# A change to a kernel

A Trainium2 kernel in raw Bass. Each change is traced through the code before it is run; then its result is given, and at the end why.

## The inputs

From the reference program:

~~~python
D_MODEL = 2048
BATCH = 1
SEQ = 256
DEPTH = 2
N_A_LAYERS = max(DEPTH // 2, 1)
N_B_LAYERS = DEPTH - N_A_LAYERS
SSM_EXPAND = 2
D_INNER = SSM_EXPAND * D_MODEL
SSM_HEAD_DIM = 64
SSM_HEADS = D_INNER // SSM_HEAD_DIM
SSM_GROUPS = 8
D_STATE = 128
D_CONV = 4
CHUNK = 128
GN = SSM_GROUPS * D_STATE
CONV_DIM = D_INNER + 2 * GN
D_IN_PROJ = D_INNER + CONV_DIM + SSM_HEADS
ATT_HEAD_DIM = 64
ATT_HEADS = D_MODEL // ATT_HEAD_DIM
KV_HEADS = 4
Q_PER_KV = ATT_HEADS // KV_HEADS
Q_WIDTH = ATT_HEADS * ATT_HEAD_DIM
KV_WIDTH = KV_HEADS * ATT_HEAD_DIM
WINDOW = 128
ROT_DIM = ATT_HEAD_DIM // 4
ROPE_THETA = 500000.0
ALPHA = (2.0 * DEPTH) ** 0.25
BETA = (8.0 * DEPTH) ** -0.25
EPS = 1e-5
DEPTH_2 = 1
N_MIXERS = 2
GRID_W = 64
NA_HEADS = 16
NA_HEAD_DIM = D_MODEL // NA_HEADS
WIN_H = 8
WIN_W = 16
ML_PROJ_FACTOR = 2
ML_INNER = ML_PROJ_FACTOR * D_MODEL
ML_HEADS = 4
ML_HEAD_DIM = ML_INNER // ML_HEADS
ML_QKV_BLOCK = 4
ML_CONV_K = 4
ML_CHUNK = 64
MLP_HIDDEN = 4 * D_MODEL
def setup_inputs(seed=0):
    out = dict(first_inputs(seed))
    for name, value in second_inputs(seed + 1).items():
        if name != "x":
            out[name + "_2"] = value
    return out
def setup_inputs(seed=0):
    import zlib
    import numpy as np
    out = dict(_drawn_inputs(seed))
    spreads = {}
    factors = {'a_conv_b': 5.252,
     'a_norm_w': 7.383,
     'kv_b': 8.0,
     'b_q_bias': 8.0,
     'b_sinks': 8.0,
     'norm_mix_2': 7.775,
     'norm_mlp_2': 9.415,
     'na_q_gain_2': 8.0,
     'na_k_gain_2': 8.0,
     'na_rel_bias_2': 2.903}
    for name, (base, spread) in spreads.items():
        noise = np.random.default_rng([zlib.crc32(name.encode()), seed]).standard_normal(out[name].shape)
        drawn = base * np.exp(spread * noise) if base else spread * noise
        out[name] = __import__('jax').numpy.asarray(drawn.astype(out[name].dtype))
    for name, factor in factors.items():
        out[name] = (out[name] * factor).astype(out[name].dtype)
    return out
~~~

## The kernel

This version passes the check below. Parts that the changes do not touch are left out, as marked.

~~~python
import numpy as np
import concourse.bass as bass
from concourse import mybir
from concourse.alu_op_type import AluOpType as ALU
from contextlib import ExitStack
F32 = mybir.dt.float32
F32R = mybir.dt.float32r
I32 = mybir.dt.int32
ACT = mybir.ActivationFunctionType
AX = mybir.AxisListType
P = 128
T = 256
D = 2048
# ... lines 14 to 18 left out
SPAN = 40
# ... lines 20 to 28 left out
def constants():
# ... lines 30 to 32 left out
    before = np.where(i[None, :] <= i[:, None], 0.0, NEG)
# ... lines 34 to 38 left out
    c[:, 640:768] = np.where(i[None, :] > i[:, None], 0.0, NEG)
# ... lines 40 to 42 left out
NH, NL = 5, 8
PAUSES = {("ao", 0, 12): 1, ("ao", 0, 14): 1}
class Unit:
    def __init__(self, stage, n, src, first, nk, feat=False, apart=None):
        self.stage, self.n, self.src, self.first, self.nk, self.feat, self.apart = stage, n, src, first, nk, feat, apart
        self.rows = 4 if feat else 2
        self.tiles = nk // self.rows
def plan():
    units, slots = [], []
    def unit(*args, **kw):
        units.append(Unit(*args, **kw))
        return [(len(units) - 1, j) for j in range(units[-1].tiles)]
    def held_back(a, b, *others):
        for part in (a[:-2], b[:-2], a[-2:], b[-2:], *others):
            slots.extend(part)
# ... lines 58 to 60 left out
    def features(stage, n, src):
        return unit(stage, n, src, 4 * n, 16, feat=True)
# ... lines 63 to 65 left out
    held_back(*[unit("ao", n, "w_ao", 16 * n, 32, apart="end" if n == 3 else None) for n in range(4)])
    slots.extend(unit("kv", 0, "w_kv", 0, 16, apart="start"))
    for n in range(4):
        slots.extend(unit("q", n, "w_bi", 8 * n, 16))
    for n in range(8):
        slots.extend(features("gate", n, "w_gate"))
    held_back(*[unit("bo", n, "w_bo", 8 * n, 16, apart="end" if n == 3 else None) for n in range(4)])
    for n in range(3):
        slots.extend(unit("v2", n, "w_qkv", 8 * n, 16, apart=None if n else "start"))
    for n in range(4):
        slots.extend(unit("k2", n, "w_qkv", 32 + 16 * n, 16))
        slots.extend(unit("q2", n, "w_qkv", 40 + 16 * n, 16))
    slots.extend(unit("v2", 3, "w_qkv", 24, 16))
    held_back(*[unit("o", n, "w_o", 8 * n, 16) for n in range(4)])
    for half in range(2):
        for n in range(8):
            slots.extend(unit("w1", 8 * half + n, "w_1", 8 * (8 * half + n), 16))
        held_back(*[unit("w2", 4 * half + n, "w_2", 64 * half + 16 * n, 32, apart="end" if half and n == 3 else None) for n in range(4)])
    visits = []
    i = 0
    while i < len(slots):
        u, j = slots[i]
        n = units[u].tiles
        for _ in range(PAUSES.get((units[u].stage, units[u].n, j), 0)):
            visits.append((i, None, []))
        def some(t, parts, *of):
            return [(i + m, 2 * (j + m) + h, t, p) for m in of for h in range(2) for p in parts]
        if units[u].feat:
            if i == 0:
                products = [(i, h, b, p) for h in range(4) for p in range(3) for b in range(2)]
            else:
                products = [(i, 4 * j + h, b, p) for p in ((3, 2) if j % 2 == 0 or i < 8 else (2, 3)) for h in range(4) for b in range(2)]
            visits.append((i, None, products))
        elif units[u].apart == "start" and j == 0:
            third = some(0, [1], 2)
            visits.append((i, i + 3, some(0, [0], 0, 1) + some(0, [1], 0, 1) + some(0, [2], 0, 1)))
            lows = some(0, [2], 2, 3)
            visits.append((i, i + 3, some(0, [0], 2) + third[:1] + some(0, [0], 3) + lows[:1]))
            visits.append((i, i + 3, lows[1:] + third[1:]))
            visits.append((i, i + 4, some(1, [0], 0) + some(1, [1], 0) + some(1, [2], 0)))
            visits.append((i, i + 4, some(1, [0], 1) + some(1, [1], 1) + some(0, [1], 3) + some(1, [2], 1)))
            visits.append((i + 1, i + 5, some(1, [0], 2, 3) + some(1, [1], 2, 3)))
            visits.append((i + 2, i + 6, some(1, [2], 2, 3)))
            i += 3
# ... lines 110 to 116 stand in the diff
        else:
            visits.append((i, None, [(i, k, t, p) for k in (2 * j, 2 * j + 1) for t in range(2) for p in range(3)]))
        i += 1
    return units, slots, visits
def marks(units, slots, visits):
    last = {}
    for v, (_, _, products) in enumerate(visits):
        for m, (i, k, t, p) in enumerate(products):
# ... lines 125 to 140 stand in the diff
    sync, high, low = out[0]
    for z in (sync, high, low):
        z.extend([("x", 0, 1), ("w", 0, 0), ("x", 1, 3), ("w", 0, 1)])
    on = {"fetched": 1, "high": 1, "low": 1}
    def advance(orders, done, reach, limit=None):
        sync, high, low = orders
        while on["low"] < min(on["high"], limit or n):
            low.append(("w", on["low"], None))
            on["low"] += 1
        while on["fetched"] < min(n, reach):
            i = on["fetched"]
            if i in (2, 4, 6):
                for z in orders:
                    z.append(("x", 2 * i, 4))
            sync.append(("w", i, None))
            on["fetched"] += 1
            if i < done + NH:
                high.append(("w", i, None))
                on["high"] += 1
        while on["high"] < min(on["fetched"], done + NH):
            high.append(("w", on["high"], None))
            on["high"] += 1
    for i in range(1, 4):
        advance(out[0], 0, i + 1)
    done = 0
    for orders, (i, limit, _) in zip(out, visits):
        done = min(i, done + 2)
# ... lines 168 to 174 stand in the diff
ORDER = [(g, n) for g in range(GROUPS) for n in ("B", "C", "x0", "x1", "x2", "x3", "z0", "z1", "z2", "z3")]
def ended(stage, n, half=1):
    return AT[INDEX[stage, n], half]
def scan_at(g):
    return ended("in", ORDER.index((g, "x3")) // 2) + (8 if g else 11)
def quad_at(Q):
    return ended("q", 0) + 6 + 5 * Q
def turned_tiles():
    return [((0, 1), (0,)), ((2, 3), (0,)), ((4, 5, 6, 7), (0,)), ((0, 1), (1,)), ((2, 3), (1,)), ((4, 5), (1,)), ((6, 7), (1,)),
            ((8, 9), (0, 1)), ((10, 11), (0, 1)), ((12, 13), (0, 1)), ((14, 15), (0, 1))]
TURNED = turned_tiles()
TURNED_AT = {(k, t): n + 1 for n, (ks, ts) in enumerate(TURNED) for k in ks for t in ts}
SEMS = ("act", "dve",
        "second", "high", "low", "aside", "weights", "x_high", "x_low",
        "par", "cst", "wd", "wd_high", "wd_low", "cwb",
        "ones", "dt_raw", "dt_in", "dt_e", "dt_al", "dt", "dt_t", "dt_tok", "da", "cum_ps", "cum_sb", "decs", "cum_out", "cum_in",
        "part", "sum", "ev", "conv", "tanh", "made", "cb_ps", "cb", "x_turned", "x_stored", "x_loaded", "xc", "dec", "mm", "y_ps", "ysum", "gated", "sq", "ssum", "ms", "rr", "rr_ps", "yn",
        "y_high", "y_low",
        "xres", "x1_out", "x1_in", "gb", "kvb", "res", "centred", "ln_ps", "ln_ev", "ln_high", "ln_low", "affine", "cols", "pos", "rope",
        "kv", "krows", "kt_ps", "kt", "qb0", "qb1", "qadd", "roped", "qt_ps", "qt", "sc_ps", "sm", "es", "e_es", "ex", "pn", "p_turned", "p_stored0", "p_stored1", "p_loaded0", "p_loaded1", "o_ps", "ot",
        "gpart", "gsum", "g_tanh", "g_z", "g_high", "g_low",
        "squares", "r1", "r2", "v2", "zeros", "bias0", "bias1", "hsq", "hr", "hn", "kq_ps", "kq_t", "k_turned", "k_stored", "k_loaded", "s2_ps", "s2", "nm2", "ex2", "pn2", "p2_ps", "p2", "edges", "o2_ps",
        "o_high", "o_low", "x3r", "x3_ps", "x3_high", "x3_low",
        "relu", "h_turned", "h_stored", "h_loaded", "h_high", "h_low", "w2r", "out")
class Waits:
    def __init__(self, eng, own=None):
        self.eng, self.mine, self.seen, self.told = eng, own, {}, 0
    def wait_ge(self, sem, n):
        if self.seen.get(sem.name, 0) < n:
            self.eng.wait_ge(sem, n)
            self.seen[sem.name] = n
# ... lines 206 to 209 left out
class Side:
    def __init__(self):
        self.work = []
    def at(self, visit, steps):
        self.work.append([visit, steps])
# ... lines 215 to 225 left out
def build(nc, a):
    ctx = ExitStack()
    with ctx:
        S = {name: ctx.enter_context(nc.semaphore("s_" + name)) for name in SEMS}
# ... lines 230 to 234 left out
        class Region:
            def __init__(self, at, n):
                self.at, self.end = at, at + n
            def __call__(self, name, shape, dt=F32):
# ... lines 239 to 241 left out
                assert self.at <= self.end, (name, self.at, self.end)
                return t
        ps = ctx.enter_context(nc.psum_tensor("ps", [P, 8, 512], F32))
        ring = Region(0, 4096 * (NH + NL))
        whi = ring("whi", [P, NH, 1024], F32R)
# ... lines 247 to 249 left out
        XT, YT = ring.end, ring.end + 32768
        KEEP = YT + 65536
        RES = KEEP + 6400
# ... lines 253 to 261 left out
        res = Region(RES, 16384)("res", [P, 2, D])
# ... lines 263 to 361 left out
        r2 = small[:, 130:132]
# ... lines 363 to 367 left out
        def banks(u):
            return (0, 1) if u % 2 == 0 else (2, 3)
        def main_and_rest(u):
            b = banks(u)[0]
# ... lines 372 to 390 left out
        def halves(i):
            return [slice(0, 512), slice(512, 1024)] if i == 0 else [slice(0, 1024)]
# ... lines 393 to 404 left out
        def quad_spans():
            return (0, slice(0, P)), (1, slice(P, 384))
# ... lines 407 to 416 left out
        def sync_program(eng):
            w = Waits(eng)
            side = Side()
            def fetch(kind, i, n):
                if kind == "x":
                    k = slice(i, i + n)
                    eng.dma_start(xraw[:, k, :], a["xt"][:, k, :]).then_inc(s_x[chunk(i)], 16)
                    return
                c = halves(i)[n or 0]
                if i >= NL:
                    w.wait_ge(S["weights"], USED[i - NL])
                u, j = SLOTS[i]
                eng.dma_start(raw[:, i % NL, c], a[UNITS[u].src][UNITS[u].first + j, :, c]).then_inc(S["second"] if n else s_raw[i % NL], 16)
            def store(n, t):
                c = slice(512 * n, 512 * n + 512)
# ... lines 432 to 437 stand in the diff
                eng.dma_start(p_way[n, :, :], p_squares[pr][:, :]).then_inc(S[f"p_stored{pr}"], 16)
                yield 2
                w.wait_ge(S[f"p_stored{pr}"], 16 * (Q + 1))
                w.wait_ge(S["o_ps"], 2 * (Q - 1) + pr + 1)
                blocks = p_way[n, :, :].rearrange("(i b) (c x) -> c b i x", i=4, c=4)
                for c in range(4):
                    eng.dma_start(pts[pr][32 * c:32 * c + 32, :, :, :, :].rearrange("p i m k a -> p i (m k a)"), blocks[c]).then_inc(S[f"p_loaded{pr}"], 16)
                yield
            def turned_keys(n):
                w.wait_ge(S["k_turned"], n + 1)
                eng.dma_start(k_way[n, :, :], k_squares[:, :]).then_inc(S["k_stored"], 16)
# ... lines 449 to 454 left out
                yield
            def turned_hidden(U):
                w.wait_ge(S["h_turned"], U + 1)
                eng.dma_start(h_way[U, :, :], h_squares[:, :]).then_inc(S["h_stored"], 16)
                yield 3
                w.wait_ge(S["h_stored"], 16 * (U + 1))
                w.wait_ge(S["h_low"], U)
                blocks = h_way[U, :, :].rearrange("(i a) (c x) -> c a i x", i=4, c=4)
                for c in range(4):
                    eng.dma_start(h_rows[32 * c:32 * c + 32, :, :], blocks[c]).then_inc(S["h_loaded"], 16)
                yield
# ... lines 466 to 477 stand in the diff
                if v == 4:
                    eng.dma_start(par[:, :], a["par"]).then_inc(S["par"], 16)
                    eng.dma_start(cst[:, :], a["cst"]).then_inc(S["cst"], 16)
# ... lines 481 to 487 stand in the diff
                i = ASIDE[layer]
                w.wait_ge(S["high"], high_at(i))
                eng.tensor_tensor(wlo[:, i % NL, 0:512], raw[:, i % NL, 0:512], whi[:, i % NH, 0:512].bitcast(F32), ALU.subtract).then_inc(S["aside"], 1)
                for n in range(3):
                    at = 11 * layer + n
                    ks, _ = TURNED[n]
                    o = slice(ks[0], ks[-1] + 1), slice(0, P)
                    w.wait_ge(S["ln_high"], at + 1)
                    eng.tensor_tensor(xlo[:, o[0], o[1]], lnt[:, at % 4, 0:P * len(ks)].rearrange("p (k t) -> p k t", k=len(ks)),
                                      xhi[:, o[0], o[1]].bitcast(F32), ALU.subtract).then_inc(S["ln_low"], 1)
            eng.memset(ones[:, :], 1.0).then_inc(S["ones"], 1)
# ... lines 499 to 514 left out
            eng.dma_start(res[:, :, :], a["x"]).then_inc(S["xres"], 16)
# ... lines 516 to 526 left out
            for n in range(4):
                c = slice(512 * n, 512 * n + 512)
                for row in range(2):
                    eng.dma_start(x1_way[:, c].rearrange("(c t r) d -> r c t d", t=2, r=2)[row], res[64 * row:64 * row + 64, :, c]).then_inc(S["x1_out"], 16)
                w.wait_ge(S["x1_out"], 32 * (n + 1))
                eng.dma_start(res[:, :, c], x1_way[:, c].rearrange("(t p) d -> p t d", t=2)).then_inc(S["x1_in"], 16)
# ... lines 533 to 543 left out
        def scalar_program(eng):
# ... lines 545 to 551 left out
            def high(kind, i, n):
                if kind == "x":
                    k = slice(i, i + n)
# ... lines 555 to 559 left out
                if i >= NH:
                    w.wait_ge(S["weights"], USED[i - NH])
                copy(whi[:, i % NH, c], raw[:, i % NL, c]).then_inc(S["high"], 1)
# ... lines 563 to 573 left out
            def copy_others(u, out, columns=False):
                w.wait_ge(S["weights"], END[u, 0])
                w.wait_ge(S["weights"], END[u, 1])
# ... lines 577 to 580 left out
            def in_proj(n):
# ... lines 582 to 584 left out
                copy_others(INDEX["in", n], sums[:, n % 2, :, :]).then_inc(S["part"], 1)
# ... lines 586 to 633 left out
            def turned(layer, n):
# ... lines 635 to 637 left out
                buf, bank = lnt[:, at % 4, :], ps[:, 4 + at % 4, :]
# ... lines 639 to 644 left out
                for j, k in enumerate(ks):
                    scale, shift = (R("g0", k), R("b0", k)) if layer == 0 else (gm[:, k:k + 1], bm[:, k:k + 1])
                    last = act(ACT.Identity, buf[:, j * width:j * width + width], bank[:, j * width:j * width + width], scale=scale, bias=shift)
                last.then_inc(S["ln_ev"], 1)
# ... lines 649 to 651 left out
            def square(c):
                for t in range(2):
                    m = 2 * c + t
                    w.wait_ge(S["squares"], m)
                    act(ACT.Square, junk[:, :], res[:, t, 512 * (c % 4):512 * (c % 4) + 512], accum_out=sqs[:, t, c % 4:c % 4 + 1]).then_inc(S["squares"], 1)
# ... lines 657 to 671 left out
            def keys():
                yield 7
                for half in range(2):
                    w.wait_ge(S["kt_ps"], half + 1)
                    copy(kt[:, 2 * half:2 * half + 2, :], ps[:, 4 + half, :].rearrange("p (h t) -> p h t", h=2)).then_inc(S["kt"], 1)
                    yield
            def queries(g):
                w.wait_ge(S["sc_ps"], 8 * g)
                for half in range(2):
                    w.wait_ge(S["qt_ps"], 2 * g + half + 1)
                    copy(qT[:, 2 * half:2 * half + 2, :], ps[:, 4 + half, :].rearrange("p (j t) -> p j t", j=2), scale=0.125).then_inc(S["qt"], 1)
# ... lines 683 to 697 left out
            def gates(n):
# ... lines 699 to 701 left out
                copy_others(INDEX["gate", n], gate[:, n % 2, 0, :].rearrange("p (k t) -> p k t", k=2), columns=True).then_inc(S["gpart"], 1)
# ... lines 703 to 709 left out
            def values(n):
                u = INDEX["v2", n]
                w.wait_ge(S["r1"], 1)
                for t in range(2):
                    w.wait_ge(S["weights"], END[u, t])
                    act(ACT.Identity, v2[:, t, 512 * n:512 * n + 512], ps[:, banks(u)[t], :], scale=r1[:, t:t + 1]).then_inc(S["v2"], 1)
                yield
            def head_norm(m):
                u = INDEX[("k2", "q2")[m % 2], m // 2]
                yield
                w.wait_ge(S["squares"], 8)
                for t in range(2):
                    for h in range(4):
                        c = 4 * t + h
                        w.wait_ge(S["weights"], END[u, t])
                        w.wait_ge(S["hsq"], 8 * m + c)
                        act(ACT.Square, junk[:, 0:P], ps[:, banks(u)[t], h * P:h * P + P], accum_out=hs[:, c:c + 1]).then_inc(S["hsq"], 1)
# ... lines 727 to 732 left out
                for t in range(2):
                    for h in range(4):
                        c = 4 * t + h
                        act(ACT.Identity, kq[:, m % 2, t, h * P:h * P + P], ps[:, banks(u)[t], h * P:h * P + P], scale=hr[:, c:c + 1]).then_inc(S["hn"], 1)
                    yield 1 if t == 0 else 6 if m % 2 == 0 else 3
                w.wait_ge(S["s2_ps"], 4 * (m // 2))
                for half in range(2):
                    if m % 2 == 0:
                        w.wait_ge(S["r1"], 3)
                        w.wait_ge(S["k_loaded"], 64 * (m // 2 + 1))
                        act(ACT.Identity, kT2[:, :, half * P:half * P + P].rearrange("p h (i a) -> p h i a", i=4), k_rows[:, :, half, :, :].rearrange("p i h a -> p h i a"), scale=gqk).then_inc(S["kq_t"], 1)
                    else:
                        w.wait_ge(S["kq_ps"], m + half)
                        o = ps[:, 4 + half, :]
                        copy(qT2[:, 2 * half:2 * half + 2, :], o.rearrange("p (j t) -> p j t", j=2)).then_inc(S["kq_t"], 1)
            def near(n):
# ... lines 749 to 766 left out
                def part(m):
                    k = 4 * n + m
                    w.wait_ge(S["o2_ps"], 4 * n + m + 2)
                    both, hi, _ = parts_of_o(k)
# ... lines 771 to 776 left out
                part(0)
                yield
                part(2)
            def into_x(n):
                yield 3
                for half in range(2):
                    w.wait_ge(S["x3_ps"], 2 * n + half + 1)
                    for i in range(2):
                        k = 4 * n + 2 * half + i
                        act(ACT.Identity, xhi[:, k, :], ps[:, 4 + (2 * n + half) % 4, i * T:i * T + T], scale=R("mlp", k)).then_inc(S["x3_high"], 1)
# ... lines 787 to 790 left out
            def hidden(U):
                u = INDEX["w1", U]
                yield
                w.wait_ge(S["h_turned"], U)
                for t in range(2):
                    w.wait_ge(S["weights"], END[u, t])
                    act(ACT.Relu, rl[:, t, :], ps[:, banks(u)[t], :]).then_inc(S["relu"], 1)
                yield 9
                if U >= 8:
                    w.wait_ge(S["weights"], END[INDEX["w2", 3], 1])
# ... lines 801 to 832 left out
            side.rest(len(VISITS) - 1)
        def vector_program(eng):
# ... lines 835 to 843 left out
            def stt(out, x, s, op, y, op2):
                return eng.scalar_tensor_tensor(out, x, s, y, op, op2)
            def low(kind, i, n):
                if kind == "x":
                    k = slice(i, i + n)
# ... lines 849 to 851 left out
                c = slice(512, 1024) if i in ASIDE else halves(i)[n or 0]
                w.wait_ge(S["high"], high_at(i, n))
                tt(ALU.subtract, wlo[:, i % NL, c], raw[:, i % NL, c], whi[:, i % NH, c].bitcast(F32)).then_inc(S["low"], 1)
# ... lines 855 to 860 left out
            def better(out, t1, t2, q):
# ... lines 862 to 866 left out
                return stt(out, t1, 1.5, ALU.add, out, ALU.mult)
            def time_steps():
# ... lines 869 to 892 left out
                for n in range(7, 0, -1):
                    w.wait_ge(mine, q)
                    q = own(stt(p, p, 1.0 / (2 * n + 1), ALU.add, s2, ALU.mult))
# ... lines 896 to 898 left out
                q = own(stt(p, p, 1.0, ALU.add, s, ALU.mult))
                w.wait_ge(mine, q)
                stt(dt, p, 2.0, ALU.mult, mx, ALU.add).then_inc(S["dt"], 1)
# ... lines 902 to 916 left out
            def rope_tables():
# ... lines 918 to 936 left out
                for bits in (9, 21, 33):
                    cs.append(float(np.round(two_pi * 2.0 ** bits) / 2.0 ** bits))
                    two_pi -= cs[-1]
                cs.append(float(np.float32(two_pi)))
                x = ang
                for part, c in ((kh, cs[0]), (kh, cs[1]), (kl, cs[0]), (kh, cs[2]), (kl, cs[1]), (kl, cs[2]), (kh, cs[3])):
                    w.wait_ge(mine, q)
                    q = own(stt(r, part, -c, ALU.mult, x, ALU.add))
# ... lines 945 to 951 left out
                for n in range(1, 17):
                    fact.append(fact[-1] * n)
# ... lines 954 to 956 left out
                for n in (13, 11, 9, 7, 5, 3):
                    w.wait_ge(mine, qs)
                    qs = own(stt(sn, sn, (-1.0) ** ((n - 1) // 2) / fact[n], ALU.add, h2, ALU.mult))
                    w.wait_ge(mine, qc)
                    qc = own(stt(cn, cn, (-1.0) ** ((n + 1) // 2) / fact[n + 1], ALU.add, h2, ALU.mult))
                yield
                w.wait_ge(mine, qs)
                qs = own(stt(sn, sn, 1.0, ALU.add, r, ALU.mult))
                w.wait_ge(mine, qc)
                qc = own(stt(cn, cn, -0.5, ALU.add, h2, ALU.mult))
# ... lines 967 to 969 left out
                q = own(stt(sin.rearrange("p t f -> p (t f)"), sn, 2.0, ALU.mult, cn, ALU.mult))
# ... lines 971 to 991 left out
            def in_proj(n):
                yield 2 if n else 1
                w.wait_ge(S["part"], n + 1)
                add_parts(INDEX["in", n], sums[:, n % 2, :, :]).then_inc(S["sum"], 1)
                yield 2 if n else 3
                last = {}
                for s in (1, 2, 3):
                    for b in convs[n]:
                        t, _ = taps(*blocks_of[n][b])
# ... lines 1001 to 1003 left out
                        w.wait_ge(mine, last.get(b, 0))
                        i = stt(z[:, s:T], sums[:, n % 2, b, 0:T - s], t[3 - s], ALU.mult, z[:, s:T], ALU.add)
                        if s == 3:
                            i.then_inc(S["conv"], 1)
                        else:
                            last[b] = own(i)
# ... lines 1010 to 1012 left out
                for b, x in enumerate(blocks_of[n]):
# ... lines 1014 to 1016 left out
                    stt(z, th[:, b, :], 1.0, ALU.add, z, ALU.mult).then_inc(S["made"], 1)
            def scan(g):
# ... lines 1019 to 1028 left out
                for h in range(8):
                    if h in (4, 5):
# ... lines 1031 to 1034 left out
                        for half in range(2):
                            z = x_rows[:, t, :].rearrange("p (i j b) -> p i j b", i=4, j=4)[:, 2 * half:2 * half + 2, :, :]
                            out = xc[:, t, :].rearrange("p (j half i b) -> p half i j b", j=4, half=2, i=2)[:, half, :, :, :]
                            steps = dt_tok[:, t, 8 * g:8 * g + 8].rearrange("p (j half) -> p half j", half=2)[:, half, :]
# ... lines 1039 to 1047 left out
                for j in range(4):
                    stt(y2[:, j, :], X[:, j, :], R("d", 4 * g + j), ALU.mult, ps[:, 4 + j // 2, (j % 2) * T:(j % 2) * T + T], ALU.add).then_inc(S["ysum"], 1)
# ... lines 1050 to 1074 left out
                for j in range(4):
                    w.wait_ge(S["rr_ps"], g + 1)
                    w.wait_ge(S["gated"], 4 * g + j + 1)
                    stt(y2[:, j, :], y2[:, j, :], R("norm_w", 4 * g + j), ALU.mult, ps[:, 7, 0:T], ALU.mult).then_inc(S["yn"], 1)
# ... lines 1079 to 1087 left out
            def residual(layer, n, t):
                c = slice(512 * n, 512 * n + 512)
                u = INDEX[("ao", "bo")[layer], n]
# ... lines 1091 to 1094 left out
                w.wait_ge(S["weights"], END[u, t])
                stt(res[:, t, c], res[:, t, c], ALPHA, ALU.mult, ps[:, banks(u)[t], :], ALU.add).then_inc(S["res"], 1)
                w.wait_ge(S["res"], 8 * layer + 2 * n + t + 1)
                return own(eng.bn_stats(stats[:, t, n, :], res[:, t, c]))
# ... lines 1099 to 1114 left out
            def centre(c, t, q):
                r = slice(512 * c, 512 * c + 512)
                w.wait_ge(mine, q)
                ts2(res[:, t, r], res[:, t, r], mv[:, t, 0:1], ALU.subtract, rs[t], ALU.mult).then_inc(S["centred"], 1)
            def ln_low(layer, n):
                at = 11 * layer + n
                ks, tiles = TURNED[n]
                o = slice(ks[0], ks[-1] + 1), slice(tiles[0] * P, tiles[-1] * P + P)
# ... lines 1123 to 1131 left out
            def layer_norm(layer):
# ... lines 1133 to 1154 left out
                for c in range(4):
                    r = slice(512 * c, 512 * c + 512)
# ... lines 1157 to 1159 left out
                    for t in range(2):
                        w.wait_ge(S["centred"], 8 * layer + 8)
                        qs.append(own(tt(ALU.mult, res[:, t, r], res[:, t, r], lngb[:, 0, r])))
                    for t in range(2):
                        w.wait_ge(mine, qs[t])
                        tt(ALU.add, res[:, t, r], res[:, t, r], lngb[:, 1, r]).then_inc(S["affine"], 1)
                    yield
            def mean_square(part):
                w.wait_ge(S["squares"], part)
# ... lines 1169 to 1171 left out
            def scale_of_x2():
# ... lines 1173 to 1177 left out
                stt(r1m, r1, 1.0 / P, ALU.mult, r1, ALU.mult).then_inc(S["r1"], 1)
                stt(gqk, R("qg"), 128.0 ** -0.5, ALU.mult, R("kg"), ALU.mult).then_inc(S["r1"], 1)
                yield
            def scale_of_x3():
                yield 2
                q = guess(r2, rms, rt1, rt2, mean_square(16))
                yield
                q = own(better(r2, rt1, rt2, q))
                yield
                q = own(better(r2, rt1, rt2, q))
                q = own(better(r2, rt1, rt2, q))
                w.wait_ge(mine, q)
                tt(ALU.mult, r2, r2, r2).then_inc(S["r2"], 1)
            def keys():
                u = INDEX["kv", 0]
# ... lines 1193 to 1195 left out
                for t in range(2):
                    b = banks(u)[t]
                    w.wait_ge(S["weights"], END[u, t])
# ... lines 1199 to 1205 left out
            def queries(g):
                u = INDEX["q", g]
# ... lines 1208 to 1210 left out
                for t in range(2):
                    w.wait_ge(S["weights"], END[u, t])
                    tt(ALU.add, qt[:, t, :], ps[:, banks(u)[t], :], qb[:, g % 2, :]).then_inc(S["qadd"], 1)
# ... lines 1214 to 1216 left out
            def quad(Q):
# ... lines 1218 to 1239 left out
                for pr in range(2):
                    c = slice(2 * pr, 2 * pr + 2)
# ... lines 1242 to 1257 left out
            def gates(n):
# ... lines 1259 to 1261 left out
                add_parts(INDEX["gate", n], gz.rearrange("p (k t) -> p k t", k=2), columns=True).then_inc(S["gsum"], 1)
# ... lines 1263 to 1265 left out
                q = own(stt(gz, gate[:, n % 2, 1, :], 1.0, ALU.add, gz, ALU.mult))
                w.wait_ge(mine, q)
                w.wait_ge(S["ot"], n + 1)
                stt(gz, gz, 0.5, ALU.mult, ot[:, k:k + 2, :].rearrange("p k t -> p (k t)"), ALU.mult).then_inc(S["g_z"], 1)
# ... lines 1270 to 1341 left out
            def into_x(n):
                u = INDEX["o", n]
                c = slice(512 * n, 512 * n + 512)
                yield
                for t in range(2):
                    w.wait_ge(S["affine"], 8 + 2 * n + t + 1)
                    w.wait_ge(S["squares"], 2 * n + t + 1)
                    w.wait_ge(S["weights"], END[u, t])
                    tt(ALU.add, res[:, t, c], res[:, t, c], ps[:, banks(u)[t], :]).then_inc(S["x3r"], 1)
                yield 2
                for half in range(2):
                    for i in range(2):
                        k = 4 * n + 2 * half + i
                        w.wait_ge(S["x3_high"], 4 * n + 2 * half + 2)
                        stt(xlo[:, k, :], ps[:, 4 + (2 * n + half) % 4, i * T:i * T + T], R("mlp", k), ALU.mult,
# ... lines 1357 to 1370 left out
                   hidden_columns(hhi, U).bitcast(F32)).then_inc(S["h_low"], 1)
            def out_of(n, *tiles):
                u = INDEX["w2", n]
                c = slice(512 * (n % 4), 512 * (n % 4) + 512)
                if n < 7:
                    yield
                for t in tiles:
                    w.wait_ge(S["r2"], 1)
                    w.wait_ge(S["x3_ps"], 2 * (n % 4) + 2)
                    w.wait_ge(S["w2r"], 2 * (n - 4) + t + 1)
                    w.wait_ge(S["x3r"], 2 * (n % 4) + t + 1)
                    w.wait_ge(S["squares"], 8 + 2 * (n % 4) + t + 1)
# ... lines 1383 to 1388 stand in the diff
            for n in range(40):
                side.at(ended("in", n), in_proj(n))
            for g in range(GROUPS):
                side.at(scan_at(g), scan(g))
            for layer, stage in enumerate(("ao", "bo")):
                for n in range(3):
                    side.at(ended(stage, n), add_done(layer, n))
                side.at(ended(stage, 3, 0), layer_norm_first(layer))
                side.at(ended(stage, 3), layer_norm(layer))
            side.at(ended("kv", 0), keys())
            for g in range(4):
                side.at(ended("q", g), queries(g))
# ... lines 1401 to 1406 left out
            for n in range(4):
                side.at(ended("k2", n), head_norm(2 * n))
                side.at(ended("k2", n) + 7, turned_keys(n))
                side.at(ended("q2", n), head_norm(2 * n + 1))
                side.at(ended("q2", n), near(n))
            for n in range(4):
                side.at(ended("o", n), into_x(n))
            side.at(ended("w1", 6), scale_of_x3())
            for U in range(16):
                side.at(ended("w1", U), hidden(U))
            for n in range(8):
# ... lines 1418 to 1425 stand in the diff
                if v == 8:
                    w.wait_ge(S["par"], 16)
                    ts(cwb[:, :], par[:, 0:240], 0.5, ALU.mult).then_inc(S["cwb"], 1)
                side.turn(v)
            side.rest(len(VISITS) - 1)
        def tensor_program(eng):
            w = Waits(eng)
            side = Side()
            def mul(out, x, y, start=True, stop=True):
                return eng.matmul(out, x, y, start=start, stop=stop, skip_group_check=True)
            def flip(out, x):
                return eng.transpose(out, x, ident if x.shape[0] == P else cst[0:x.shape[0], 0:x.shape[0]])
            def wait_for_banks(u):
                if u < 2:
                    return
                x = UNITS[u - 2]
                n = x.n
                if x.stage == "in":
                    w.wait_ge(S["sum"], n + 1)
                elif x.stage in ("ao", "bo"):
                    w.wait_ge(S["res"], 8 * (x.stage == "bo") + 2 * n + 2)
                elif x.stage == "kv":
                    w.wait_ge(S["kv"], 4)
                elif x.stage == "q":
                    w.wait_ge(S["qadd"], 2 * n + 2)
                elif x.stage == "gate":
                    w.wait_ge(S["gsum"], n + 1)
                elif x.stage == "v2":
                    w.wait_ge(S["v2"], 2 * n + 2)
                elif x.stage in ("k2", "q2"):
                    w.wait_ge(S["hn"], 16 * n + 8 + 8 * (x.stage == "q2"))
                elif x.stage == "o":
                    w.wait_ge(S["x3r"], 2 * n + 2)
                elif x.stage == "w1":
                    w.wait_ge(S["relu"], 2 * n + 2)
                else:
                    w.wait_ge(S["w2r"], 2 * n + 2)
            def factor(x, k, tiles, part):
                high = part == 0
                if x.stage == "in":
                    w.wait_ge(S["x_high" if high else "x_low"], chunk(k) + 1)
                    return (xhi, xlo)[part]
                if x.stage == "ao":
                    w.wait_ge(S["y_high" if high else "y_low"], k + 1)
                    return (yhi, ylo)[part]
                if x.stage in ("kv", "q", "gate", "v2", "k2", "q2"):
                    at = max(TURNED_AT[k, t] for t in tiles)
                    w.wait_ge(S["ln_high" if high else "ln_low"], at + (11 if x.stage in ("v2", "k2", "q2") else 0))
                    return (xhi, xlo)[part]
                if x.stage == "bo":
                    w.wait_ge(S["g_high" if high else "g_low"], k // 2 + 1)
                    return (ghi, glo)[part]
                if x.stage == "o":
                    w.wait_ge(S["o_high" if high else "o_low"], k // 2 + 1)
                    return (ohi, olo)[part]
                if x.stage == "w1":
                    w.wait_ge(S["x3_high" if high else "x3_low"], k + 1)
                    return (xhi, xlo)[part]
                w.wait_ge(S["h_high" if high else "h_low"], 8 * (x.n // 4) + k // 4 + 1)
                return (hhi, hlo)[part]
            def weight(i, k, part):
                rows = UNITS[SLOTS[i][0]].rows
                c = slice(k % rows * (1024 // rows), (k % rows + 1) * (1024 // rows))
                if part == 0:
                    w.wait_ge(S["high"], high_at(i, c.start // 512))
                elif i in ASIDE and c.start == 0:
                    w.wait_ge(S["aside"], ASIDE.index(i) + 1)
                else:
                    w.wait_ge(S["low"], high_at(i, c.start // 512))
                return whi[:, i % NH, c] if part == 0 else wlo[:, i % NL, c]
            opened = set()
            def product(v, m, i, k, x, p):
                u = SLOTS[i][0]
                unit = UNITS[u]
# ... lines 1500 to 1506 stand in the diff
                    if p == 3:
                        factor(unit, k, (0, 1), 0)
                        factor(unit, k, (0, 1), 1)
                        q = mul(bank, left, xhl[:, k, :, :].rearrange("p s t -> p (s t)"), start=k == 0, stop=False)
                    else:
# ... lines 1512 to 1520 stand in the diff
            def time_steps():
                w.wait_ge(S["wd_low"], 1)
                w.wait_ge(S["x_low"], 5)
                for k in range(16):
                    mul(ps[:, 7, 0:T], wdhl[:, k, :, :].rearrange("p s h -> p (s h)"), xhi[:, k, :], start=k == 0, stop=False)
                    q = mul(ps[0:64, 7, 0:T], wdhl[:, k, 0, :], xlo[:, k, :], start=False, stop=k == 15)
                q.then_inc(S["dt_in"], 1)
                yield 8
                dt = d64[7]
                w.wait_ge(S["cst"], 16)
                w.wait_ge(S["dt_raw"], 2)
# ... lines 1532 to 1539 left out
                for t in range(2):
                    mul(ps[0:64, 7, t * P:t * P + P], da_tok[:, t, :], tri)
                    mul(ps[:, 7, T + t * 64:T + t * 64 + 64], tri, da_tok[:, t, :])
                mul(ps[:, 7, T + 128:T + 192], ones[:, :], da_tok[:, 0, :]).then_inc(S["cum_ps"], 1)
            def scan(g):
# ... lines 1545 to 1547 left out
                mul(ps[:, 4, 0:T], Bm[:, 0:P], Cm)
                mul(ps[:, 4, T:384], Bm[:, P:T], Cm[:, P:T]).then_inc(S["cb_ps"], 1)
                yield 12
                for j in range(4):
# ... lines 1552 to 1557 left out
                    for i in range(2):
                        h = 2 * j + i
                        w.wait_ge(S["mm"], 8 * g + h + 1)
                        mul(ps[64 * i:64 * i + 64, 4 + j // 2, c:c + T], xc[:, 0, 64 * h:64 * h + 64], cum[:, h, 0:T], stop=False)
                    for i in range(2):
                        h = 2 * j + i
                        q = mul(ps[64 * i:64 * i + 64, 4 + j // 2, c + P:c + T], xc[:, 1, 64 * h:64 * h + 64], cum[:, h, T:384], start=False)
# ... lines 1565 to 1569 left out
                for t in range(2):
                    q = mul(ps[:, 7, T + t:T + t + 1], ssum[:, t * P:t * P + P], ones[:, 0:1])
# ... lines 1572 to 1578 left out
            def turned(layer, n):
# ... lines 1580 to 1585 left out
                for j, k in enumerate(ks):
                    for t in tiles:
                        c = j * width + (t - tiles[0]) * P
                        q = flip(ps[:, 4 + at % 4, c:c + P], res[:, t, k * P:k * P + P])
# ... lines 1590 to 1599 left out
            def keys():
# ... lines 1601 to 1603 left out
                for half in range(2):
                    for i in range(2):
                        for t in range(2):
                            q = flip(ps[:, 4 + half, i * T + t * P:i * T + t * P + P], krows[:, t, 2 * half + i, :])
                    q.then_inc(S["kt_ps"], 1)
                    yield
            def queries(g):
# ... lines 1611 to 1616 left out
                for half in range(2):
                    for j in range(2):
                        for t in range(2):
                            q = flip(ps[:, 4 + half, j * T + t * P:j * T + t * P + P], qt[:, t, (2 * half + j) * P:(2 * half + j) * P + P])
                    q.then_inc(S["qt_ps"], 1)
                yield
            def quad(Q):
# ... lines 1624 to 1630 left out
                for pr in range(2):
                    h = 2 * (Q % 2) + pr
                    for t, n in ((0, P), (1, T)):
                        for i in range(2):
                            r = slice(64 * i, 64 * i + 64)
                            q = mul(ps[:, quad_bank(2 * pr + i), t * P:t * P + n], qT[r, h, t * P:t * P + P], kt[r, g, 0:n])
# ... lines 1637 to 1642 left out
                for pr in range(2):
                    w.wait_ge(S[f"p_loaded{pr}"], 64 * (Q + 1))
                    for i in range(2):
                        o = ps[64 * i:64 * i + 64, 4, pr * T:pr * T + T]
                        mul(o, vt[:, 0, g * 64:g * 64 + 64], queries_of_keys(pr, i, 0, 1), stop=False)
                        q = mul(o[:, P:T], vt[:, 1, g * 64:g * 64 + 64], queries_of_keys(pr, i, 2), start=False)
                    q.then_inc(S["o_ps"], 1)
            def head_norm(n):
# ... lines 1651 to 1653 left out
                for half in range(2):
                    for j in range(2):
                        for t in range(2):
                            q = flip(ps[:, 4 + half, j * T + t * P:j * T + t * P + P], kq[:, 1, t, (2 * half + j) * P:(2 * half + j) * P + P])
                    q.then_inc(S["kq_ps"], 1)
            def near(n):
                yield 10
                for h in range(4):
# ... lines 1662 to 1664 left out
                    for t in range(2):
                        q = mul(ps[:, 4 + h, t * KEYS:t * KEYS + KEYS], qT2[:, h, t * P:t * P + P], kT2[:, h, t * (T - KEYS):t * (T - KEYS) + KEYS])
# ... lines 1667 to 1680 left out
                for pr in range(2):
# ... lines 1682 to 1684 left out
                    for m in (2 * pr, 2 * pr + 1):
# ... lines 1686 to 1688 left out
                        mul(o[:, 0:KEYS], v2[:, 0, H * P:H * P + P], pt2[:, m, 0:KEYS], stop=False)
                        q = mul(o[:, T - KEYS:T], v2[:, 1, H * P:H * P + P], pt2[:, m, KEYS:2 * KEYS], start=False)
                        q.then_inc(S["o2_ps"], 1)
                    yield
            def into_x(n):
                yield 3
                w.wait_ge(S["x3r"], 2 * n + 2)
                for half in range(2):
                    w.wait_ge(S["x3_low"], 2 * (2 * n + half) - 6)
                    for i in range(2):
                        k = 4 * n + 2 * half + i
                        for t in range(2):
                            q = flip(ps[:, 4 + (2 * n + half) % 4, i * T + t * P:i * T + t * P + P], res[:, t, k * P:k * P + P])
# ... lines 1702 to 1717 left out
            for v, (_, _, products) in enumerate(VISITS):
                for m, (i, k, x, p) in enumerate(products):
                    product(v, m, i, k, x, p)
                side.turn(v)
            side.rest(len(VISITS) - 1)
        block = ctx.enter_context(nc.Block())
        @block.sync
        def _(eng):
            sync_program(eng)
        @block.scalar
        def _(eng):
            scalar_program(eng)
        @block.vector
        def _(eng):
            vector_program(eng)
        @block.gpsimd
        def _(eng):
            gpsimd_program(eng)
        @block.tensor
        def _(eng):
# ... lines 1738 to 1800 left out
def neighbours(rel):
    col = np.arange(64)
    start = np.clip(col - 8, 0, 48)
    half, c, row, key_c, key_row = np.meshgrid(np.arange(2), np.arange(32), np.arange(4), np.arange(SPAN), np.arange(4), indexing="ij")
    c, key_c = c + 32 * half, key_c + 24 * half
# ... lines 1806 to 1820 left out
~~~

## The check

Each version is built for the chip and then run in the instruction-level simulator with its race detector on. The run must end, and the outputs must be finite and agree with the reference within bounds. A version can fail by a data race, a semaphore race, a deadlock, NaN or inf, wrong values, a read of memory that it has not written, or a refusal by the build. The simulator fills memory that was never written with NaN and refuses most reads of bytes that still belong to an earlier tile. The race detector takes semaphore waits and drains, with what follows from them, as order. Queue order serves between TensorE's matmuls and transposes, except in the row-tile case below; on another engine it does not order a compute instruction's write after an earlier compute instruction's read, whatever the distance. It also counts as data races, when nothing orders them, two engines on one PSUM bank and 32-partition quadrant, reads included; two matmuls from different row tiles of one tiling mode into one bank and quadrant; and two Pool instructions in which different Q7 cores both read or both write the same 16 partitions, the cores being counted from each operand's start partition. A wait on an engine's compute instruction covers its earlier compute instructions. Most reads of SBUF or PSUM bytes last written under another tensor's name are refused, padding included.

## Change 1, to the kernel above

~~~diff
--- before.py
+++ after.py
@@ -110,7 +110,9 @@
         elif units[u].apart == "end" and j == n - NH:
             for t in range(2):
                 for m in range(NH):
-                    visits.append((i + m * t, i + NH + 1 + (t and m > NH - 3), some(t, range(3), m)))
+                    split = t and m == NH - 1 and units[u].stage == "w2"
+                    products = [(a, k, t, 10 + 3 * half + p) for half in range(2) for a, k, _, p in some(t, range(3), m)] if split else some(t, range(3), m)
+                    visits.append((i + m * t, i + NH + 1 + (t and m > NH - 3), products))
             i += NH - 1
         elif j == n - 1:
             visits.append((i, None, some(0, range(3), 0) + some(1, range(3), 0)))
@@ -125,16 +127,20 @@
             u = slots[i][0]
             last["used", i] = v, m
             last["end", u, t] = v, m
+            if 10 <= p < 13:
+                last["half"] = v, m
     used, end, count, where = {}, {}, {}, {}
     for n, at in enumerate(sorted(set(last.values()))):
         count[at] = n + 1
     for key, at in last.items():
-        if key[0] == "used":
+        if key == "half":
+            half = count[at]
+        elif key[0] == "used":
             used[key[1]] = count[at]
         else:
             end[key[1:]] = count[at]
             where[key[1:]] = at[0]
-    return count, used, end, where
+    return count, used, end, where, half
 def feed(slots, visits):
     n = len(slots)
     out = [([], [], []) for _ in visits]
@@ -168,7 +174,7 @@
         advance(orders, done, done + (NL if i > 3 else 5), limit)
     return out
 UNITS, SLOTS, VISITS = plan()
-MARK, USED, END, AT = marks(UNITS, SLOTS, VISITS)
+MARK, USED, END, AT, HALF = marks(UNITS, SLOTS, VISITS)
 FEED = feed(SLOTS, VISITS)
 INDEX = {(x.stage, x.n): u for u, x in enumerate(UNITS)}
 ASIDE = [SLOTS.index((INDEX[stage, 0], 2)) for stage in ("kv", "v2")]
@@ -432,6 +438,12 @@
                 w.wait_ge(S["w2r"], 2 * (4 + n) + t + 1)
                 eng.dma_start(a["out"][0, :, c].rearrange("(r c) d -> c r d", r=4)[32 * t:32 * t + 32], res[:, t, c]).then_inc(S["out"], 16)
                 yield
+            def store_last():
+                for half in range(2):
+                    c = slice(1536 + 256 * half, 1792 + 256 * half)
+                    w.wait_ge(S["w2r"], 16 + half)
+                    eng.dma_start(a["out"][0, :, c].rearrange("(r c) d -> c r d", r=4)[32:64], res[:, 1, c]).then_inc(S["out"], 16)
+                yield
             def turned_weights(Q, pr):
                 n = 2 * Q + pr
                 w.wait_ge(S["p_turned"], n + 1)
@@ -466,12 +478,13 @@
             for U in range(16):
                 side.at(ended("w1", U) + 4, turned_hidden(U))
             for n in range(4):
-                for t in range(2):
+                for t in range(2 if n < 3 else 1):
                     side.at(ended("w2", 4 + n, t) + (n < 3), store(n, t))
                 side.at(ended("k2", n) + 8, turned_keys(n))
             for Q in range(8):
                 for pr in range(2):
                     side.at(quad_at(Q) + 6 + 2 * pr, turned_weights(Q, pr))
+            side.at(ended("w2", 7, 1), store_last())
             for v, orders in enumerate(FEED):
                 for order in orders[0]:
                     fetch(*order)
@@ -481,7 +494,7 @@
                     eng.dma_start(wd[:, :, :], a["w_dt"]).then_inc(S["wd"], 16)
                 side.turn(v)
             side.rest(len(VISITS) - 1)
-            w.wait_ge(S["out"], 8 * 16)
+            w.wait_ge(S["out"], 9 * 16)
         def gpsimd_program(eng):
             w = Waits(eng)
             def lows_aside(layer):
@@ -1383,6 +1396,14 @@
                     w.wait_ge(S["weights"], END[u, t])
                     stt(res[:, t, c], ps[:, banks(u)[t], :], r2[:, t:t + 1], ALU.mult, res[:, t, c], ALU.add).then_inc(S["w2r"], 1)
                 yield
+            def out_last():
+                b = ps[:, banks(INDEX["w2", 7])[1], :]
+                for half in range(2):
+                    c = slice(256 * half, 256 * half + 256)
+                    x = res[:, 1, 1536 + 256 * half:1792 + 256 * half]
+                    w.wait_ge(S["weights"], END[INDEX["w2", 7], 1] if half else HALF)
+                    stt(x, b[:, c], r2[:, 1:2], ALU.mult, x, ALU.add).then_inc(S["w2r"], 1)
+                yield
             scaled = {}
             side.at(9, time_steps())
             side.at(19, rope_tables())
@@ -1418,8 +1439,8 @@
                 if n < 7:
                     side.at(ended("w2", n), out_of(n, 0, 1))
                 else:
-                    for t in range(2):
-                        side.at(ended("w2", n, t), out_of(n, t))
+                    side.at(ended("w2", n, 0), out_of(n, 0))
+                    side.at(ended("w2", n, 1), out_last())
             for v, orders in enumerate(FEED):
                 for order in orders[2]:
                     low(*order)
@@ -1500,7 +1521,7 @@
                 if u not in opened:
                     wait_for_banks(u)
                     opened.add(u)
-                last = k == unit.nk - 1 and p == (3 if unit.feat and i >= 8 else 2)
+                last = k == unit.nk - 1 and p == (3 if unit.feat and i >= 8 else 2 if p < 10 else 15 if p > 12 else 12)
                 if unit.feat:
                     left = weight(i, k, p == 2)[:, x * P:x * P + P]
                     bank = ps[:, banks(u)[x], :]
@@ -1512,9 +1533,11 @@
                         right = factor(unit, k, (0, 1), p == 1)[:, k, :]
                         q = mul(bank[:, 0:T] if p == 0 else bank[:, T:2 * T], left, right, start=k == 0 and p == 0, stop=last)
                 else:
-                    left = factor(unit, k, (x,), p == 2)
-                    right = weight(i, k, p == 1)
-                    q = mul(ps[:, banks(u)[x], :], left[:, k, x * P:x * P + P], right, start=(u, x) not in opened, stop=last)
+                    part = p if p < 10 else (p - 10) % 3
+                    c = slice(0, 512) if p < 10 else slice(0, 256) if p < 13 else slice(256, 512)
+                    left = factor(unit, k, (x,), part == 2)
+                    right = weight(i, k, part == 1)
+                    q = mul(ps[:, banks(u)[x], c], left[:, k, x * P:x * P + P], right[:, c], start=(u, x) not in opened, stop=last)
                     opened.add((u, x))
                 if (v, m) in MARK:
                     q.then_inc(S["weights"], 1)
~~~

### Trace

1. The hunks, in order.
- `plan`: the last visit (t = 1, m = NH − 1 = 4) of the "end" w2 unit is doubled. Products get p = 10..12 for half 0 and p = 13..15 for half 1.
- `marks`: adds the key `"half"`, the last product with p in 10..12, and returns its count on `S["weights"]`.
- `HALF` is unpacked.
- Sync: `store_last` issues two DMAs from `res[:, 1, 1536:1792]` and `res[:, 1, 1792:2048]`, after `w2r` reaches 16 and 17.
- Sync schedule: `store(3, 1)` is dropped and `store_last` is placed at `ended("w2", 7, 1)`.
- The final wait on `out` goes from 128 to 144.
- Vector: `out_last` issues two `stt` reading halves of `ps[:, banks(u)[1], :]`, writing `res`, incrementing `w2r`.
- Vector schedule: `out_of(7, 1)` is replaced by `out_last`.
- `product`: `last` is extended to p = 12 and 15.
- `product`: the matmul output and `right` are narrowed to columns `c`.

2. Which unit is split? `apart="end" if half and n == 3` gives unit ("w2", 7), with nk = 32, rows = 2 and tiles n = 16. The branch is taken at j = 16 − 5 = 11. For m = 4, `some(1, range(3), 4)` yields slot i + 4 and k = 2·15 + h = 30, 31, with p = 0, 1, 2. The split list is:
- m = 0..5: (30, p 10, 11, 12), (31, p 10, 11, 12)
- m = 6..11: (30, p 13, 14, 15), (31, p 13, 14, 15)

Units "ao" and "bo" fail the test `stage == "w2"` and keep their old products.

3. The marks. `last["half"]` ends at (v, 5), the product k = 31, p = 12. `last["used", i+4]` and `last["end", u, 1]` both move to (v, 11). The new position (v, 5) is sorted just before (v, 11), and this is the final visit. If the old last count was N, then HALF = N and END[u, 1] = N + 1, and all earlier counts stay the same. The test `key == "half"` comes before `key[0]`, so the string key is handled. Both products carry `then_inc(S["weights"], 1)` through `MARK`, so both waits can be met.

4. Do the split products compute the same sum? `part = (p - 10) % 3` gives 0, 1, 2 for each half, matching the old p. `weight` returns 512 columns (1024 // rows), so `right[:, 0:256]` and `right[:, 256:512]` pair with the same output columns. `(u, 1)` entered `opened` at k = 0, so `start` is False. The Trainium skill, "PSUM — Partial Sum Buffer", states that a matmul without `first_mm` adds where the written bit is set and that `last_mm` has no observable effect. Earlier full-width matmuls set the bits on all 512 columns. The `stop` at k = 31, p = 12 therefore does not disturb the second half. The arithmetic is unchanged.

5. `last` parses as 3 for late feature units, else 2 when p < 10, else 15 when p > 12, else 12. For unsplit products this is the old value. For the split it is true at m = 5 and m = 11 only.

6. Counts on `w2r`. `out_of(0..6)` gives 14 increments and `out_of(7, 0)` gives the 15th. `out_last` gives 16 and 17. `store(3, 0)` waits for 2·7 + 0 + 1 = 15, and `store_last` waits for 16 and then 17. Each wait matches the `stt` that wrote the columns being stored: 1536:1792 and then 1792:2048. All increments come from the Vector engine.

7. Counts on `out`. Stores for n = 0..2 are 6 DMAs, `store(3, 0)` is one more, and `store_last` adds two. That is 9 × 16 = 144, equal to the new wait. The destination `[32:64]` equals `32 * t:32 * t + 32` at t = 1. Its shape is [32, 4, 256] against a source of [128, 256], which is the old form at half width. The two destinations are disjoint.

8. Waits that left with `out_of(7, 1)`: `r2` ≥ 1, `x3_ps` ≥ 8, `w2r` ≥ 2·3 + 1 + 1 = 8, `x3r` ≥ 8 and `squares` ≥ 8 + 6 + 1 + 1 = 16. The first two were made by `out_of(7, 0)` with the same values. The last three were made by it only at 7, 7 and 15. Is `res[:, 1, 1536:2048]` still ordered after its earlier accesses?
- `out_of(3, 0, 1)` at t = 1 waited for `x3r` ≥ 8 and `squares` ≥ 16 on this engine.
- The earlier writer of these bytes is `out_of(3)` at t = 1, increment 8 of `w2r`. TensorE's `wait_for_banks` for ("w2", 7) looks at unit u − 2 = ("w2", 5) and waits `w.wait_ge(S["w2r"], 2 * n + 2)` = 12.
- `out_last` waits on `weights` ≥ HALF, which is incremented by a later matmul of that unit, so increment 8 precedes it through that chain.

The `res` accesses stay ordered.

9. The PSUM bank. Both halves lie in one bank, `banks(u)[1]`, which is 1 or 3 according to the parity of u. Columns 0:256 are bytes 0 to 1023 of the 2 KiB bank, and columns 256:512 are bytes 1024 to 2047. All 128 partitions, so all four quadrants, are involved. The first trip of `out_last` runs:
`w.wait_ge(S["weights"], END[INDEX["w2", 7], 1] if half else HALF)` with half = 0, which waits for N,
then `stt(x, b[:, c], ...)`, which reads columns 0:256.

Count N fires when product m = 5 completes. TensorE then has products m = 6..11 to run, six matmuls into `ps[:, banks(u)[1], 256:512]`.

10. Does any wait separate those six matmuls from the Vector read?
- The read would have to follow count N + 1, but it waits only for N.
- In the other direction, the matmuls would have to wait for `w2r` ≥ 16. Their waits come from `factor` (`h_high`, `h_low`) and `weight` (`high`, `low`).
- Those counts were already reached by m = 0..5 for the same k and slot, so `Waits.seen` emits nothing.
- `wait_for_banks(u)` ran once, when the unit opened, with 12.

The Vector read and the six TensorE writes are therefore unordered. The PSUM page cited in step 4 states that two engines on one bank and quadrant collide even at disjoint columns, and that guards must go by bank and quadrant rather than by address. The check counts exactly this as a data race. The detector goes by missing order, so timing does not hide it.

11. Remaining places. The second trip of `out_last` waits for N + 1, after the final matmul, so its read is safe. The two `stt` write disjoint `res` columns and need no wait between them. `out_of(7, 0)` reads `banks(u)[0]` while TensorE writes `banks(u)[1]`, a different bank. The new `stt` has one PSUM tensor input, an SBUF pointer scalar `r2[:, 1:2]` and fp32 operands, all legal on VectorE. No memory is added. The body of `Side.turn` and `Side.rest` is left out, so the placing of `store_last` within the final turn rests on the printed `side.at` line. Its waits depend only on Vector increments, which depend on TensorE, so no cycle is visible.

12. Weighing. The semaphore counts on `weights`, `w2r` and `out` close, the dropped waits are covered by earlier ones, and the sums are unchanged. One fault remains and is present on every schedule: the first `stt` of `out_last` reads the bank of unit ("w2", 7), tile 1, after `HALF` only, while six matmuls into the other half of that bank are unordered with it. The forecast is a data race reported as a PSUM bank conflict between VectorE and TensorE in the last visit.

Verdict before the run: it fails with a data race (chance of passing: 4 in 100).

### Result

The version failed with a data race.

~~~text
PsumBankConflict: PSUM bank conflict (core 0): DVE READ(ps) and the earlier PE WRITE(ps) both use PSUM bank 1, partitions 0-31, and nothing orders them: the earlier instruction is PE instruction #9934 and engine DVE is only synchronized with PE instructions through #9928.
Prior Instruction I-22345 :  PE Matmult out=[dt.float32@ps_set+768:[[4096, 128], [1, 256]]] in=[dt.float32r@whi_49_set+1792:[[5120, 128], [1, 256]], dt.float32r@hlo_128_set+8064:[[8192, 128], [1, 128]]] start_tensor_calc=False stop_tensor_calc=True tile_size=(128, 128) tile_position=(0, 0)  update:S[s_weights]++1
Current Instruction I-10263 : DVE TensorScalarPtr wait:S[s_weights]>=813 out=[dt.float32@res_56_set+3584:[[4096, 128], [1, 256]]] in=[dt.float32@ps_set+512:[[4096, 128], [1, 256]], dt.float32@small_55_set+131:[[280, 128], [1, 1]], dt.float32@res_56_set+3584:[[4096, 128], [1, 256]]] op0=AluOpType.mult reverse0=False op1=AluOpType.add reverse1=False apply_transpose=False is_tensor_scalar_addr=False is_scalar_tensor_tensor=True is_tensor_tensor_scan=False negate_second_output=False  update:S[s_w2r]++1
~~~

## Trying a fix

Step 10 of the trace found this fault. PE #9934 is its last half-1 matmul, columns 256:512 of bank 1; the DVE `stt` reads 0:256 after `HALF` = 813, which reaches only #9928, six matmuls earlier. A repair must keep those six out of bank 1.

~~~diff
--- before.py
+++ after.py
@@ -1398,10 +1398,14 @@
                 yield
             def out_last():
-                b = ps[:, banks(INDEX["w2", 7])[1], :]
-                for half in range(2):
-                    c = slice(256 * half, 256 * half + 256)
-                    x = res[:, 1, 1536 + 256 * half:1792 + 256 * half]
-                    w.wait_ge(S["weights"], END[INDEX["w2", 7], 1] if half else HALF)
-                    stt(x, b[:, c], r2[:, 1:2], ALU.mult, x, ALU.add).then_inc(S["w2r"], 1)
+                u = INDEX["w2", 7]
+                b = ps[:, banks(u)[1], :]
+                x = res[:, 1, 1536:1792]
+                w.wait_ge(S["weights"], HALF)
+                stt(x, b[:, 0:256], r2[:, 1:2], ALU.mult, x, ALU.add).then_inc(S["w2r"], 1)
+                x = res[:, 1, 1792:2048]
+                q = own(stt(x, b[:, 256:512], r2[:, 1:2], ALU.mult, x, ALU.add))
+                w.wait_ge(S["weights"], END[u, 1])
+                w.wait_ge(mine, q)
+                stt(x, ps[:, banks(u - 1)[1], 256:512], r2[:, 1:2], ALU.mult, x, ALU.add).then_inc(S["w2r"], 1)
                 yield
             scaled = {}
@@ -1538,5 +1542,7 @@
                     left = factor(unit, k, (x,), part == 2)
                     right = weight(i, k, part == 1)
-                    q = mul(ps[:, banks(u)[x], c], left[:, k, x * P:x * P + P], right[:, c], start=(u, x) not in opened, stop=last)
+                    if p > 12:
+                        w.wait_ge(S["w2r"], 14)
+                    q = mul(ps[:, banks(u - 1 if p > 12 else u)[x], c], left[:, k, x * P:x * P + P], right[:, c], start=(p == 13 and k == unit.nk - 2) or (u, x) not in opened, stop=last)
                     opened.add((u, x))
                 if (v, m) in MARK:
~~~

After `HALF` the six matmuls write bank 3, opened afresh at k = 30, p = 13, after `w2r` 14 shows its old sum read. Bank 1 keeps the second half's products through k = 29; two adds, ordered by `mine`, join both parts. Counts 16 and 17 stay. Risks are the left-out body of `own`, a mid-group read of bank 1, which `scan` already does likewise, and slightly changed rounding. No deadlock is visible, so passing is likely. Chance of passing: 90 in 100.

The patched version passed the check.

The run confirms that no unordered access to bank 1 is left and that the sums hold in the simulator; the patched version was not run on a chip. The patch cures the fault and keeps the early add of columns 0:256. It gives up the single add for the upper half, which now takes two. "A repair must keep those six out of bank 1" is too strong: waiting for `END` before the first `stt` would also do, at the cost of the overlap.

## Why change 1 failed

The deciding rule is in the Trainium skill, "PSUM — Partial Sum Buffer": two engines on one bank and quadrant collide even at disjoint columns. Before the change, `out_of` waited for `END[u, t]`, after the bank's last matmul.

By that page a chip raises status 1004 and the reader mostly gets wrong data when the accesses overlap (not run).

The trace in hindsight. Steps 9 and 10 decided it, and they hold.

The message settles "1 or 3" as bank 1. The patched version also lacks the waits that step 8 listed as dropped, so in the simulator the chain traced there suffices. Step 11 rested on the left-out bodies of `Side.turn` and `Side.rest`, and said so. The trace named no second fault, and the run of the patched version showed none.

To carry over. When the tail of an accumulation is split by columns so that part of the result can be read early, check that every matmul after the awaited count that writes the bank and quadrants being read is ordered after the read. Disjoint columns of one PSUM bank and quadrant do not separate two engines.
